# A change to a kernel

A Trainium2 kernel in raw Bass. Each change is traced through the code before it is run; then its result is given, and at the end why.

## The inputs

From the reference program:

~~~python
D_MODEL = 1024
BATCH = 1
SEQ = 256
DEPTH = 2
D_A = 512
CONV_WIDTH = 3
H_B = 4
DK_B = 128
DV_B = 128
D_BK = H_B * DK_B
D_BV = H_B * DV_B
HGRN_CHUNK = 16
G_C = 4
GC_CH = 128
D_C = G_C * GC_CH
SGU_CHUNK = 128
D_FF = 2816
N_EXPERTS = 8
TOP_K = 2
D_FF_EXPERT = 2816
N_DENSE = (DEPTH + 1) // 2
N_MOE = DEPTH // 2
N_IN = 3 * D_A + 2 * D_BK + 2 * D_BV + 2 * D_C + 3 * D_MODEL
EPS = 1e-6
LB_FLOOR = 1e-30
kernel_name = "hybrid_conv_hgrn2_gmlp_moe_adaln"
_drawn_inputs = setup_inputs
def setup_inputs(seed: int = 0) -> dict:
    key = jax.random.key(seed)
    ks = jax.random.split(key, 32)
    f32 = jnp.float32
    def nrm(k, shape, scale):
        return jax.random.normal(k, shape, f32) * scale
    return {
        "x": nrm(ks[0], (BATCH, SEQ, D_MODEL), 1.0),
        "c": nrm(ks[1], (BATCH, D_MODEL), 1.0),
        "ada_w": nrm(ks[2], (DEPTH, D_MODEL, 6 * D_MODEL), D_MODEL ** -0.5),
        "ada_b": nrm(ks[3], (DEPTH, 6 * D_MODEL), 0.02),
        "norm_mix_w": 1.0 + nrm(ks[4], (DEPTH, D_MODEL), 0.02),
        "norm_ffn_w": 1.0 + nrm(ks[5], (DEPTH, D_MODEL), 0.02),
        "w_in": nrm(ks[6], (DEPTH, D_MODEL, N_IN), D_MODEL ** -0.5),
        "conv_w": nrm(ks[7], (DEPTH, CONV_WIDTH, D_A), CONV_WIDTH ** -0.5),
        "hgrn_lb_logits": nrm(ks[8], (DEPTH, D_BK), 0.5),
        "hgrn_norm_w": 1.0 + nrm(ks[9], (DEPTH, D_BV), 0.02),
        "sgu_norm_w": 1.0 + nrm(ks[10], (DEPTH, D_C), 0.02),
        "sgu_w": nrm(ks[11], (DEPTH, G_C, SGU_CHUNK, SGU_CHUNK), SGU_CHUNK ** -0.5),
        "sgu_b": 1.0 + nrm(ks[12], (DEPTH, G_C, SGU_CHUNK), 0.1),
        "w_br_a": nrm(ks[13], (DEPTH, D_A, D_MODEL), D_A ** -0.5),
        "w_br_b": nrm(ks[14], (DEPTH, D_BV, D_MODEL), D_BV ** -0.5),
        "w_br_c": nrm(ks[15], (DEPTH, D_C, D_MODEL), D_C ** -0.5),
        "w_o": nrm(ks[16], (DEPTH, D_MODEL, D_MODEL), D_MODEL ** -0.5),
        "ffn_w1": nrm(ks[17], (N_DENSE, D_MODEL, D_FF), D_MODEL ** -0.5),
        "ffn_w3": nrm(ks[18], (N_DENSE, D_MODEL, D_FF), D_MODEL ** -0.5),
        "ffn_w2": nrm(ks[19], (N_DENSE, D_FF, D_MODEL), D_FF ** -0.5),
        "moe_router_w": nrm(ks[20], (N_MOE, D_MODEL, N_EXPERTS), D_MODEL ** -0.5),
        "moe_router_b": nrm(ks[21], (N_MOE, N_EXPERTS), 0.01),
        "moe_w1": nrm(ks[22], (N_MOE, N_EXPERTS, D_MODEL, D_FF_EXPERT), D_MODEL ** -0.5),
        "moe_w3": nrm(ks[23], (N_MOE, N_EXPERTS, D_MODEL, D_FF_EXPERT), D_MODEL ** -0.5),
        "moe_w2": nrm(ks[24], (N_MOE, N_EXPERTS, D_FF_EXPERT, D_MODEL), D_FF_EXPERT ** -0.5),
        "final_norm_w": 1.0 + nrm(ks[25], (D_MODEL,), 0.02),
    }
def setup_inputs(seed=0):
    import zlib
    import numpy as np
    out = dict(_drawn_inputs(seed))
    spreads = {}
    factors = {'hgrn_lb_logits': 3.821,
     'hgrn_norm_w': 14.009,
     'sgu_norm_w': 17.71,
     'moe_router_b': 33.455,
     'final_norm_w': 7.944,
     'norm_ffn_w': 3.29}
    for name, (base, spread) in spreads.items():
        noise = np.random.default_rng([zlib.crc32(name.encode()), seed]).standard_normal(out[name].shape)
        drawn = base * np.exp(spread * noise) if base else spread * noise
        out[name] = __import__('jax').numpy.asarray(drawn.astype(out[name].dtype))
    for name, factor in factors.items():
        out[name] = (out[name] * factor).astype(out[name].dtype)
    return out
~~~

## The kernel

This version passes the check below. Parts that the changes do not touch are left out, as marked.

~~~python
from contextlib import ExitStack
import concourse.bass as bass
from concourse import mybir
P = 128
F32 = mybir.dt.float32
F32R = mybir.dt.float32r
I32 = mybir.dt.int32
U32 = mybir.dt.uint32
U8 = mybir.dt.uint8
ALU = mybir.AluOpType
ACT = mybir.ActivationFunctionType
AX_X = mybir.AxisListType.X
T = 256
TT = T // P
D = 1024
KD = D // P
HB = 4
FF = 2816
NF = FF // P
NE = 8
DEPTH = 2
# ... lines 22 to 24 left out
CAP = 104
# ... lines 26 to 35 left out
PIECE = 1024
# ... lines 37 to 39 left out
NPC = HID + NF
RAW = 11
# ... lines 42 to 44 left out
NADA = 6 * DEPTH
ADA_ORDER = [0, 1, 2, 3, 4, 5, 6, 7, 11, 8, 9, 10]
FFN_ADA = [5, 6, 7, 11]
FFN_TAKE = [4, 4] + [3] * 8 + [0]
# ... lines 49 to 57 left out
def unit_plan():
    plan = [(("x", j), "A") for j in range(4)] + [(("vec", 0), "A")]
    for l in range(DEPTH):
# ... lines 61 to 68 left out
        if l == 0:
            plan += [(("ffn", j), "D") for j in range(NF)]
    plan += [("logits", "D"), ("rank", "D")]
    plan += [(("htok", j), "A") for j in range(4)] + [(("xtok", j), "A") for j in range(4)]
    plan += [(("g2", j), "A") for j in range(2)] + [("sel0", "gates")]
    return plan
def event_plan():
    plan = []
# ... lines 77 to 83 stand in the diff
        plan += [((l, "norm2"), "A")]
        if l == 0:
            plan += [(("ada", s), "D") for s in FFN_ADA]
            plan += [("down0", "D"), ("down1", "D")]
    plan += [("gather0", "tokens")]
    return plan
UNITS = unit_plan()
EVENTS = event_plan()
UNIT_AT = {k: n for n, (k, _) in enumerate(UNITS)}
EVENT_AT = {k: n for n, (k, _) in enumerate(EVENTS)}
def unit_signals():
    used = direct = 0
    signal = {}
    for key, _ in UNITS:
# ... lines 98 to 101 left out
        elif kind in HEAD_GROUPS or kind in ("gatea", "gateb", "gatec"):
            used += 2
            signal[key] = ("used", used, used)
        else:
            direct += 1
            signal[key] = ("direct", direct, used)
    return signal, used
SIGNAL, NSPLIT = unit_signals()
USED0 = NSPLIT + 1
def dense_pieces():
    sections = iter(ADA_ORDER)
    out = []
# ... lines 114 to 120 stand in the diff
                out += [("split", "w_in", l, q * 256, COLS[g], 512) for q in range(4)]
            else:
                out += [("split", "w_in", l, q * 512, COLS[g] + 256 * j, 256) for j in range(2) for q in range(2)]
        for b in BRANCHES:
            gates = [("split", "w_in", l, q * 512, GATE0[b] + 256 * j, 256) for j in range(4) for q in range(2)]
            if b == BRANCHES[0]:
                out += gates + section()
# ... lines 128 to 132 left out
        if l == 0:
            ada = sum((section() for _ in FFN_ADA), [])
            for pair in range(NF // 2):
                out += [("split", w, 0, q * 512, 256 * pair, 256) for w in ("ffn_w1", "ffn_w3") for q in range(2)]
                out += ada[:FFN_TAKE[pair]]
                ada = ada[FFN_TAKE[pair]:]
            assert not ada
            out += [(("down", f), "ffn_w2", 0, f * P, 0, PIECE) for f in range(NF)]
    assert next(sections, None) is None
    return out
PIECES = dense_pieces()
# ... lines 144 to 151 stand in the diff
def low_owners():
    count = {"V": 0, "G": 0}
    out = []
    for n in range(NSPLIT):
        who = "G" if heads_piece(n) or n % 2 else "V"
        count[who] += 1
# ... lines 158 to 160 left out
def emptied(plan, upto, who):
    return sum(1 for _, w in plan[:upto + 1] if w == who)
def program(nc, x, c, ada_w, ada_b, norm_mix_w, norm_ffn_w, w_in, conv_w, lb_logits, hgrn_norm_w,
# ... lines 164 to 166 left out
    with ExitStack() as ctx:
        def sb(name, shape, dt=F32):
            return ctx.enter_context(nc.sbuf_tensor(name, shape, dt))
        def sem(name):
            return ctx.enter_context(nc.semaphore(name))
        psU = [ctx.enter_context(nc.psum_tensor(f"psU{i}", [P, 512], F32)) for i in range(4)]
        psA = [ctx.enter_context(nc.psum_tensor(f"psA{i}", [P, 512], F32)) for i in range(4)]
        T_BANKS = [psA[2 * (EVENT_AT["gather0"] % 2) + j] for j in range(2)]
        Y_BANKS = [psA[2 * ((EVENT_AT["gather0"] + 1) % 2) + j] for j in range(2)]
        raw = sb("raw", [P, RAW, PIECE])
        split = sb("split", [P, SPL, 2, PIECE], F32R)
        with ExitStack() as dense:
            hS = dense.enter_context(nc.sbuf_tensor("hS", [P, 2, KD, T], F32R))
# ... lines 180 to 185 stand in the diff
        work = sb("work", [P, 10, 1024])
        sc = sb("sc", [P, 3, HB, P])
        masks = sb("masks", [P, NLEV - 1, P], U8)
        wT = sb("wT", [P, DEPTH, HB, P])
        sgub = sb("sgub", [P, DEPTH, HB, P])
        vecs = sb("vecs", [P, NA_ROWS + NB_ROWS])
        mod = sb("mod", [P, DEPTH, 48])
        wm = sb("wm", [P, DEPTH, 2, KD])
        cact = sb("cact", [P, KD])
        lbs = sb("lbs", [P, DEPTH, 3, HB])
        ident = sb("ident", [P, P])
        ones = sb("ones", [P, P])
        tri = sb("tri", [P, P])
        rstd = sb("rstd", [P, T])
# ... lines 200 to 214 left out
        FB, KB, QB, GB, QT, KT, ITOK, AB, AC, AH = (work[:, j, :] for j in range(10))
        VTOK, UB, GS, YB, OSQ, OSD = AB, AC, KB, FB, KT, QT
# ... lines 217 to 222 left out
        xtok = work[:, 2:4, :]
        oacc = work[:, 4:6, :]
        ye = work[:, 6, :]
        scf = sc[:, :, :, :].rearrange("p a b c -> p (a b c)")
        gwT = scf[:, 0:2 * T].rearrange("p (a t) -> p a t", t=T)
        sel = scf[:, 2 * T:2 * T + 4 * CAP].rearrange("p (a t s) -> p a t s", a=2, t=TT)
# ... lines 229 to 236 stand in the diff
        s_fw = sem("finalw_loaded")
# ... lines 238 to 243 stand in the diff
        s_unit = sem("unit_ready")
        s_uA = sem("act_unit_emptied")
        s_uD = sem("dve_unit_emptied")
        s_ev = sem("event_ready")
        s_eA = sem("act_event_emptied")
        s_eD = sem("dve_event_emptied")
        s_cact = sem("cact_ready")
        s_lbsig = sem("lb_sigmoid_ready")
        s_mod = sem("modulation_ready")
        s_sq = sem("squares_ready")
        s_r = sem("rstd_ready")
        s_xr = sem("normed_chunk_ready")
        s_hh = sem("h_high_ready")
        s_h = sem("h_low_ready")
        s_a = sem("act_step")
# ... lines 259 to 274 left out
        s_raw = [sem(f"piece{i}_loaded") for i in range(RAW)]
# ... lines 276 to 309 left out
        def _(sp):
            xr = x[0].rearrange("(t p) d -> p t d", p=P)
            sp.dma_start(xrow, xr).then_inc(s_x, 16)
            tensors = {"ada_w": ada_w, "w_in": w_in, "w_o": w_o, "ffn_w1": ffn_w1, "ffn_w3": ffn_w3, "ffn_w2": ffn_w2,
                       "w_br_a": w_br_a, "w_br_b": w_br_b, "w_br_c": w_br_c}
            ordinal = {pos: n for n, pos in enumerate(SPLIT_POS)}
            ada_n = {pos: n for n, pos in enumerate(ADA_POS)}
            def released(pos):
                use = PIECES[pos][0]
                if use == "split":
                    who, count = LOW[ordinal[pos]]
# ... lines 321 to 326 stand in the diff
                    sp.wait_ge(s_down, use[1] + 1)
                else:
                    sp.wait_ge(s_ev, EVENT_AT["down1"] + 1)
            for pos, (_, name, l, row, col, cols) in enumerate(PIECES):
                if pos >= RAW:
                    released(pos - RAW)
                k = PIECE // cols
                src = tensors[name][l, row:row + k * P, col:col + cols].rearrange("(k p) n -> p k n", p=P)
                sp.dma_start(raw[:, pos % RAW, :].rearrange("p (k n) -> p k n", k=k), src) \
                    .then_inc(s_raw[pos % RAW], 16)
# ... lines 337 to 346 left out
            def load_piece(n, k, src):
                slot = (RAW0 + n) % RAW
                sp.dma_start(raw[:, slot, :].rearrange("p (k n) -> p k n", k=k), src).then_inc(s_raw[slot], 16)
            def first_pieces(i, e):
                for n, (k, src) in enumerate(item_sources(e)[:RAW]):
                    sp.lower_ap(src)
                    who, count = low_part(NPC - RAW + n)
                    sp.wait_ge(s_lo[who], (i - 1) * LOWS[who] + (LOW0[who] + count))
                    load_piece(n, k, src)
            def other_pieces(i, e):
                for n, (k, src) in list(enumerate(item_sources(e)))[RAW:]:
                    sp.lower_ap(src)
                    who, count = low_part(n - RAW)
                    sp.wait_ge(s_lo[who], i * LOWS[who] + (LOW0[who] + count))
# ... lines 361 to 368 left out
            sp.wait_ge(s_items, 1)
# ... lines 370 to 375 left out
            sp.wait_ge(s_fin, 2)
            sp.dma_start(out[0].rearrange("(t p) d -> p t d", p=P), oacc).then_inc(s_out, 16)
            sp.wait_ge(s_out, 16)
        @block.gpsimd
        def _(pool):
            step = 0
            def link(ins):
                nonlocal step
                step += 1
                ins.then_inc(s_pool, 1)
                pool.wait_ge(s_pool, step)
# ... lines 387 to 430 left out
        def _(pe):
            units, events, pieces, direct = [0], [0], [0], [0]
            def open_unit(key):
                n = units[0]
                assert UNITS[n][0] == key, (key, UNITS[n])
                if n >= 4:
                    who = UNITS[n - 4][1]
                    pe.wait_ge(s_uA if who == "A" else s_uD, emptied(UNITS, n - 4, who))
                units[0] += 1
                return psU[n % 4]
            def open_event(key):
                n = events[0]
                assert EVENTS[n][0] == key, (key, EVENTS[n])
                if n >= 2:
                    who = EVENTS[n - 2][1]
                    pe.wait_ge(s_eA if who == "A" else s_eD, emptied(EVENTS, n - 2, who))
                events[0] += 1
                return psA[2 * (n % 2)], psA[2 * (n % 2) + 1]
            def mm(o, a, b, start, stop):
                return pe.matmul(o, a, b, start=start, stop=stop, skip_group_check=True)
            def next_split():
                n = pieces[0]
                pieces[0] += 1
                who, count = LOW[n]
                pe.wait_ge(s_lo[who], count)
                return split[:, n % SPL, 0, :], split[:, n % SPL, 1, :]
            def next_direct():
                pos = DIRECT_POS[direct[0]]
                direct[0] += 1
                pe.wait_ge(s_raw[pos % RAW], 16 * (pos // RAW + 1))
# ... lines 461 to 467 left out
            def project(key, chunk=None):
                for j in range(2):
                    bank = open_unit(key(j))
                    for q in range(2):
                        w = next_split()
                        for m in range(2):
                            for kk in range(4):
                                if chunk and j == 0 and m == 0:
                                    chunk(4 * q + kk)
                                last = tile(bank[:, m * T:(m + 1) * T], w, 4 * q + kk, kk * 256 + m * P,
                                            q == 0 and m == 0 and kk == 0, q == 1 and kk == 3)
                        last.then_inc(s_used, 1)
                    yield j
            def project_rows(key):
                banks = [open_unit(key(tt)) for tt in range(TT)]
                for q in range(4):
                    w = next_split()
                    for tt in range(TT):
                        for kk in range(2):
                            for wp, hp in ((0, 0), (1, 0), (0, 1)):
                                last = mm(banks[tt][:, :], hS[:, hp, 2 * q + kk, tt * P:(tt + 1) * P],
                                          w[wp][:, kk * 512:(kk + 1) * 512], (q, kk, wp, hp) == (0, 0, 0, 0),
                                          (q, kk, hp) == (3, 1, 1))
                    last.then_inc(s_used, 1)
# ... lines 492 to 508 stand in the diff
                else:
                    pe.wait_ge(s_qk, l * (NLEV - 1) + j)
                banks = open_event((l, "lev", j))
                ks, qs = (KB, QB) if j == 0 else (KT, QT)
                for tt in range(TT if j < NLEV - 1 else 1):
                    for h in range(HB):
# ... lines 515 to 517 left out
                last.then_inc(s_ev, 1)
            def sgu_mix(l):
                pe.wait_ge(s_uD, emptied(UNITS, UNIT_AT[(l, "v", 1)], "D"))
                banks = open_event((l, "sgu"))
# ... lines 522 to 526 left out
                last.then_inc(s_ev, 1)
            def attend(l):
                pe.wait_ge(s_eD, emptied(EVENTS, EVENT_AT[(l, "lev", NLEV - 1)], "D"))
                pe.wait_ge(s_uA, emptied(UNITS, UNIT_AT[(l, "i", 1)], "A"))
                banks = open_event((l, "o"))
# ... lines 532 to 538 left out
                last.then_inc(s_ev, 1)
            def head_stat(l):
                pe.wait_ge(s_osq, l + 1)
                banks = open_event((l, "ostat"))
                for j in range(2):
                    last = mm(banks[j][:, :], ones[:, :], OSQ[:, j * 512:(j + 1) * 512], True, True)
                last.then_inc(s_ev, 1)
# ... lines 546 to 553 stand in the diff
                lev = 0
                for g in HEAD_GROUPS:
                    rows = g in ("i", "v")
                    run = project_rows(lambda j: (l, g, j)) if rows else \
                        project(lambda j: (l, g, j), chunk if g == "f" else None)
                    for j in run:
# ... lines 560 to 575 stand in the diff
                    for j in range(4):
                        bank = open_unit((l, "y" + b, j))
                        ws = ws or [next_direct() for _ in range(4)]
                        for m in range(2):
                            for k in range(4):
                                col = (2 * j + m) * P
                                last = mm(bank[:, m * T:(m + 1) * T], ws[k][:, col:col + P],
# ... lines 583 to 602 left out
            def dense_ffn():
                for pair in range(NF // 2):
                    banks = [open_unit(("ffn", 2 * pair + m)) for m in range(2)]
                    for which in range(2):
                        for q in range(2):
                            w = next_split()
                            for m in range(2):
                                for kk in range(4):
                                    k = 4 * q + kk
                                    if pair == 0 and which == 0 and m == 0 and k % 2 == 0:
                                        pe.wait_ge(s_h, 4 + k // 2 + 1)
# ... lines 614 to 618 left out
                for key in ("down0", "down1"):
                    banks = open_event(key)
# ... lines 621 to 624 left out
                for f in range(NF):
                    w = next_direct()
                    if f % 2 == 0:
                        pe.wait_ge(s_uD, emptied(UNITS, UNIT_AT[("ffn", f + 1)], "D"))
# ... lines 629 to 678 left out
            for key, src in (("htok", merged), ("xtok", xT)):
                for j in range(4):
                    bank = open_unit((key, j))
                    tt, half = j // 2, j % 2
# ... lines 683 to 702 left out
            def scatter(j):
                tt, half = j // 2, j % 2
# ... lines 705 to 714 left out
            with pe.Fori(0, n_items) as i:
                def piece(n, stationary, outs):
                    who, count = low_part(n)
# ... lines 718 to 775 left out
        def _(act):
            step = [0]
            def link(ins):
                step[0] += 1
                ins.then_inc(s_a, 1)
                act.wait_ge(s_a, step[0])
            split_now = [0]
            def high_parts(upto):
                for n in range(split_now[0], min(upto, NSPLIT)):
                    pos = SPLIT_POS[n]
                    act.wait_ge(s_raw[pos % RAW], 16 * (pos // RAW + 1))
                    if n >= SPL:
                        act.wait_ge(s_used, n - SPL + 1)
                    copy(split[:, n % SPL, 0, :], raw[:, pos % RAW, :]).then_inc(s_hi, 1)
                split_now[0] = max(split_now[0], min(upto, NSPLIT))
            def unit(key):
                kind, count, used = SIGNAL[key]
# ... lines 793 to 799 left out
                act.wait_ge(s_used if kind == "used" else s_unit, count)
                return psU[UNIT_AT[key] % 4]
            def event(key):
                n = EVENT_AT[key]
                act.wait_ge(s_ev, n + 1)
                return psA[2 * (n % 2)], psA[2 * (n % 2) + 1]
            def copy(o, i):
                return act.activation(o, i, ACT.Copy)
            for dst, src in stacks:
                act.dma_start(dst, src).then_inc(s_small, 16)
            act.wait_ge(s_x, 16)
            for dst, src in more_small:
                act.dma_start(dst, src).then_inc(s_more, 16)
            for j in range(4):
                copy(xT[:, 2 * j:2 * j + 2, :].rearrange("p a b -> p (a b)"), unit(("x", j))[:, :]).then_inc(s_uA, 1)
            copy(vecs[:, :], unit(("vec", 0))[:, 0:NA_ROWS + NB_ROWS]).then_inc(s_uA, 1)
            act.wait_ge(s_uA, 5)
# ... lines 817 to 854 stand in the diff
                norm(l, 0)
                for g in HEAD_GROUPS:
                    for j in range(2):
                        if g == "ah":
                            continue
                        bank = unit((l, g, j))
                        if g == "f":
                            act.activation(half(FB, j), bank[:, :], ACT.Sigmoid)
                            act.activation(half(KB, j), bank[:, :], ACT.Sigmoid, scale=-1.0).then_inc(s_uA, 1)
                        elif g in ("q", "g"):
                            act.activation(sig[:, j, :], bank[:, :], ACT.Sigmoid).then_inc(s_sig, 1)
                        elif g == "v":
                            link(act.activation(sig[:, 2 + j, :], bank[:, :], ACT.Square, accum_out=vst[:, j:j + 1]))
                            std(vst[:, 2 + j:3 + j], vst[:, j:j + 1], 512).then_inc(s_vst, 1)
                        else:
                            if g == "u" and j == 0:
# ... lines 871 to 876 stand in the diff
                for n, b in enumerate(BRANCHES):
                    for j in range(4):
                        bank = unit((l, "gate" + b, j))
                        if n == 0:
                            act.wait_ge(s_uD, emptied(UNITS, UNIT_AT[(l, "g", 1)], "D"))
                        elif n == 1:
                            act.wait_ge(s_uD, emptied(UNITS, UNIT_AT[(l, "ya", j)], "D"))
# ... lines 884 to 893 stand in the diff
                bank = unit(("ffn", f))
                act.activation(sig[:, f % 4, 0:T], bank[:, 0:T], ACT.Sigmoid).then_inc(s_sig, 1)
            mixer(1)
            act.wait_ge(s_prob, 1)
            act.activation(cur[:, 2:4], cur[:, 0:2], ACT.Sigmoid)
            act.activation(cur[:, 4:6], cur[:, 0:2], ACT.Sigmoid, scale=-1.0).then_inc(s_prob, 1)
            for key, dst in (("htok", htok), ("xtok", xtok)):
                for j in range(4):
                    copy(dst[:, j // 2, (j % 2) * 512:(j % 2 + 1) * 512], unit((key, j))[:, :]).then_inc(s_uA, 1)
            for j in range(2):
                copy(g2bc[:, j * 512:(j + 1) * 512], unit(("g2", j))[:, :]).then_inc(s_uA, 1)
# ... lines 905 to 915 left out
            with act.Fori(0, n_items) as i:
# ... lines 917 to 921 left out
                def tiles_high(g):
                    tiles = GROUPS[g]
                    act.wait_ge(s_turn, i * len(GROUPS) + (g + 1))
                    copy(hidE[:, 0, tiles[0]:tiles[-1] + 1, :].rearrange("p a b -> p (a b)"),
                         T_BANKS[g % 2][:, 0:len(tiles) * CAP]).then_inc(s_hhi, 1)
                for n in range(NPC):
                    pos = RAW0 + n
                    act.wait_ge(s_raw[pos % RAW], i * (16 * NPC // RAW) + 16 * (pos // RAW + 1))
                    act.wait_ge(s_used, i * NPC + (USED0 + n - SPL + 1))
                    copy(split[:, (NSPLIT + n) % SPL, 0, :], raw[:, pos % RAW, :]).then_inc(s_hi, 1)
# ... lines 932 to 944 left out
            for tt in range(TT):
                act.wait_ge(s_fst, tt + 1)
                act.activation(work[:, 8 + tt, :], oacc[:, tt, :], ACT.Square, accum_out=vst[:, tt:tt + 1]).then_inc(s_a, 1)
                step[0] += 1
                act.wait_ge(s_a, step[0])
                std(vst[:, 2 + tt:3 + tt], vst[:, tt:tt + 1], D).then_inc(s_vst, 1)
        @block.vector
        def _(dve):
            step = [0]
            def link(ins):
                step[0] += 1
                ins.then_inc(s_v, 1)
            def settle():
                dve.wait_ge(s_v, step[0])
            split_now = [0]
            def low_parts(upto):
                for n in range(split_now[0], min(upto, NSPLIT)):
                    if LOW[n][0] == "V":
                        dve.wait_ge(s_hi, n + 1)
                        TTN(split[:, n % SPL, 1, :], raw[:, SPLIT_POS[n] % RAW, :],
                            split[:, n % SPL, 0, :].bitcast(F32), ALU.subtract).then_inc(s_lo["V"], 1)
                split_now[0] = max(split_now[0], min(upto, NSPLIT))
            def unit(key):
                kind, count, used = SIGNAL[key]
# ... lines 969 to 975 stand in the diff
                dve.wait_ge(s_used if kind == "used" else s_unit, count)
                return psU[UNIT_AT[key] % 4]
            def unit_done(key):
                dve.wait_ge(s_uD, emptied(UNITS, UNIT_AT[key], "D"))
            def event(key):
                n = EVENT_AT[key]
                dve.wait_ge(s_ev, n + 1)
                return psA[2 * (n % 2)], psA[2 * (n % 2) + 1]
            TTN, TS, STT = dve.tensor_tensor, dve.tensor_scalar, dve.scalar_tensor_tensor
# ... lines 985 to 1003 left out
            TTN(lbs[:, 1, 1, :], vecs[:, LB_ROW + HB:LB_ROW + 2 * HB], vecs[:, LB_ROW:LB_ROW + HB],
                ALU.subtract).then_inc(s_lbsig, 1)
            link(dve.memset(lbs[:, 0, 1, :], 1.0))
            link(dve.memset(lbs[:, 0, 2, :], LB_FLOOR))
            dve.wait_ge(s_cact, 2)
            link(TS(lbs[:, 1, 0, :], lbs[:, 1, 0, :], 0.0, 1.0, ALU.max, ALU.min))
            settle()
            link(TS(lbs[:, 1, 1, :], lbs[:, 1, 0, :], -1.0, 1.0, ALU.mult, ALU.add))
# ... lines 1012 to 1027 stand in the diff
                dst = mod[:, l, 8 * part:8 * part + 8]
                TTN(dst, bank[:, 0:KD], vecs[:, ADA_B + 8 * s:ADA_B + 8 * s + 8], ALU.add).then_inc(s_eD, 1)
                if part in (1, 4):
                    second = part // 4
                    dve.wait_ge(s_eD, emptied(EVENTS, EVENT_AT[("ada", s)], "D"))
                    w = BV + (NFFN if second else NMIX) + KD * l
                    STT(wm[:, l, second, :], dst, 1.0, vecs[:, w:w + KD], ALU.add, ALU.mult).then_inc(s_mod, 1)
# ... lines 1035 to 1048 stand in the diff
                h = 2 ** (j - 1)
                F, G, q, k, qt, kt = (b.rearrange("p (n c h) -> p n c h", c=2, h=h) for b in (FB, GB, QB, KB, QT, KT))
                if j > 1:
                    dve.wait_ge(s_ev, EVENT_AT[(l, "lev", j - 1)] + 1)
                settle()
                if j == 1:
                    link(dve.tensor_copy(kt[:, :, 0, :], k[:, :, 0, :]))
# ... lines 1056 to 1068 left out
            def keep_scores(l, j):
                banks = event((l, "lev", j))
                if j == 0:
                    dve.wait_ge(s_sc, l + 1)
                else:
                    dve.wait_ge(s_eD, emptied(EVENTS, EVENT_AT[(l, "lev", j - 1)], "D"))
                if j == NLEV - 1:
                    ins = dve.tensor_copy(sc[:, 2, :, :].rearrange("p h t -> p (h t)"), banks[0][:, :])
                else:
                    m = masks[:, j:j + 1, :].to_broadcast([P, HB, P])
                    for tt in range(TT):
                        ins = dve.copy_predicated(sc[:, tt, :, :], m, banks[tt][:, :].rearrange("p (h t) -> p h t", h=HB))
                ins.then_inc(s_eD, 1)
            def gated(l, g, j, dst):
                bank = unit((l, g, j))
                dve.wait_ge(s_sig, SIG0[l] + {"q": 0, "g": 2}[g] + j + 1)
                TTN(half(dst, j), sig[:, j, :], bank[:, :], ALU.mult).then_inc(s_uD, 1)
            SIG0 = [0, 4 + NF]
            def turn_gating():
                for l in range(DEPTH):
                    bank = unit(("wt", l))
                    for g in range(HB):
                        ins = TTN(wT[:, l, g, :], bank[:, g * P:(g + 1) * P], tri[:, :], ALU.mult)
                    ins.then_inc(s_uD, 1)
            def mixer(l):
# ... lines 1094 to 1104 stand in the diff
                settle()
                link(dve.memset(GB, 1.0))
                for h in range(HB):
                    dve.wait_ge(s_uA, emptied(UNITS, UNIT_AT[(l, "f", h // 2)], "A"))
                    o = slice(h * T, (h + 1) * T)
                    link(TS(FB[:, o], FB[:, o], lbs[:, l, 1, h:h + 1], lbs[:, l, 2, h:h + 1], ALU.mult, ALU.add))
# ... lines 1111 to 1120 left out
                for j in range(2):
                    bank = unit((l, "ah", j))
                    dve.wait_ge(s_uA, emptied(UNITS, UNIT_AT[(l, "ac", j)], "A"))
                    TTN(half(AC, j), half(AC, j), bank[:, :], ALU.mult).then_inc(s_uD, 1)
# ... lines 1125 to 1142 left out
                for j in range(2):
# ... lines 1144 to 1146 left out
                    settle()
                    if j == 0:
                        dve.wait_ge(s_y, 3 * l + 1)
                    TS(half(VTOK, j), bank[:, :], vst[:, 4 + j:5 + j], None, ALU.mult).then_inc(s_uD, 1)
                    if j == 0:
                        prepare(l, 8)
# ... lines 1153 to 1159 stand in the diff
                    ins = STT(YB[:, g * T:(g + 1) * T].rearrange("p (n t) -> p n t", n=TT),
                              banks[g // 2][:, (g % 2) * T:(g % 2 + 1) * T].rearrange("p (n t) -> p n t", n=TT),
                              vecs[:, w:w + 1], sgub[:, l, g:g + 1, :].to_broadcast([P, TT, P]), ALU.mult, ALU.add)
                    if g < HB - 1:
                        link(ins)
                ins.then_inc(s_eD, 1)
# ... lines 1166 to 1179 stand in the diff
                link(TTN(half(YB, 0), half(OSD, 0), banks[0][:, :], ALU.mult))
                TTN(half(YB, 1), half(OSD, 1), banks[1][:, :], ALU.mult).then_inc(s_eD, 1)
                settle()
                dve.wait_ge(s_eD, emptied(EVENTS, EVENT_AT[(l, "o")], "D"))
                unit_done((l, "g", 1))
                for h in range(HB):
                    w = BV + HNW + HB * l + h
# ... lines 1187 to 1197 stand in the diff
                        if n == 0:
                            TTN(m, sig[:, j, :], bank[:, :], ALU.mult).then_inc(s_uD, 1)
                        else:
                            TTN(sig[:, j, :], sig[:, j, :], bank[:, :], ALU.mult).then_inc(s_uD, 1)
                            unit_done((l, "y" + b, j))
                            if n == 2:
                                dve.wait_ge(s_mg, 8 * l + j + 1)
                            TTN(m, m, sig[:, j, :], ALU.add).then_inc(s_mg, 1)
                    if n < 2:
                        modulate(6 * l + 2 + n)
                dve.wait_ge(s_eD, emptied(EVENTS, EVENT_AT[("ada", 6 * l + 2)], "D"))
                for j in range(4):
                    bank = unit((l, "wo", j))
                    for m in range(2):
                        ch = 2 * j + m
                        ins = STT(xT[:, ch, :], bank[:, m * T:(m + 1) * T], mod[:, l, 16 + ch:17 + ch], xT[:, ch, :],
                                  ALU.mult, ALU.add)
                        if m:
                            ins.then_inc(s_uD, 1)
# ... lines 1217 to 1226 left out
            for f in range(NF):
# ... lines 1228 to 1231 left out
                TTN(hidden0[:, f, :], sig[:, f % 4, 0:T], bank[:, T:2 * T], ALU.mult).then_inc(s_uD, 1)
# ... lines 1233 to 1240 left out
            dve.wait_ge(s_eD, emptied(EVENTS, EVENT_AT[("ada", 11)], "D"))
            for e in range(2):
                banks = event(f"down{e}")
                for m in range(4):
                    ch = 4 * e + m
                    ins = STT(xT[:, ch, :], banks[m // 2][:, (m % 2) * T:(m % 2 + 1) * T],
                              mod[:, 0, 40 + ch:41 + ch], xT[:, ch, :], ALU.mult, ALU.add)
                    if m == 3:
                        ins.then_inc(s_eD, 1)
# ... lines 1250 to 1252 left out
            dve.wait_ge(s_eD, emptied(EVENTS, EVENT_AT["down1"], "D"))
# ... lines 1254 to 1297 left out
            while shift < NO:
                dst = 4 if src == 3 else 3
# ... lines 1300 to 1321 left out
            def select(row, last):
# ... lines 1323 to 1334 left out
                for tt in range(TT):
                    link(TS(sel[:, 0, tt, :], slots[:, :], cur[:, 4 + tt:5 + tt], None, ALU.is_equal))
                    ins = TS(sel[:, 1, tt, :], slots[:, :], cur[:, 4 + tt:5 + tt], cur[:, tt:tt + 1],
# ... lines 1338 to 1341 left out
            for ch in range(KD):
                ins = TS(g2col[:, ch * P:(ch + 1) * P], ones[:, :], mod[:, 1, 40 + ch:41 + ch], None, ALU.mult)
# ... lines 1344 to 1357 left out
            before = step[0]
            STEPS = len(GROUPS) + 9
            with dve.Fori(0, n_items) as i:
# ... lines 1361 to 1367 left out
                def hidden_rows(g):
                    width = len(GROUPS[g]) * P
                    one = psU[2 * (g % 2)][0:CAP, 0:width]
# ... lines 1371 to 1453 left out
~~~

## The check

Each version is built for the chip and then run in the instruction-level simulator with its race detector on. The run must end, and the outputs must be finite and agree with the reference within bounds. A version can fail by a data race, a semaphore race, a deadlock, NaN or inf, wrong values, a read of memory that it has not written, or a refusal by the build. The simulator fills memory that was never written with NaN and refuses most reads of bytes that still belong to an earlier tile.

## Change 1, to the kernel above

~~~diff
--- before.py
+++ after.py
@@ -77,7 +77,7 @@
     for l in range(DEPTH):
         plan += [((l, "norm1"), "A")]
         if l == 0:
-            plan += [(("ada", 0), "D"), (("ada", 1), "D")]
+            plan += [(("ada", 1), "D"), (("ada", 0), "D")]
         plan += [((l, "lev", j), "D") for j in range(NLEV)]
         plan += [((l, "sgu"), "D"), ((l, "o"), "D"), ((l, "ostat"), "A")]
         plan += [(("ada", 6 * l + s), "D") for s in (2, 3, 4)]
@@ -114,7 +114,8 @@
     def section():
         s = next(sections)
         return [(("ada", k), "ada_w", s // 6, k * P, (s % 6) * D, PIECE) for k in range(KD)]
-    out += section() + section()
+    for zero, one in zip(section(), section()):
+        out += [zero, (("mod", one[0][1]),) + one[1:]]
     for l in range(DEPTH):
         for g in HEAD_GROUPS:
             if g in ("i", "v"):
@@ -144,8 +145,10 @@
 RAW0 = len(PIECES)
 SPLIT_POS = [pos for pos, p in enumerate(PIECES) if p[0] == "split"]
 ADA_POS = [pos for pos, p in enumerate(PIECES) if p[0][0] == "ada"]
+MOD_POS = [pos for pos, p in enumerate(PIECES) if p[0][0] == "mod"]
+ADA_DONE = {s: KD * (n + 1) for n, s in enumerate(s for s in ADA_ORDER if s != 1)}
 DIRECT_POS = [pos for pos, p in enumerate(PIECES) if p[0][0] in ("direct", "down")]
-assert len(SPLIT_POS) == NSPLIT and len(ADA_POS) == NADA * KD
+assert len(SPLIT_POS) == NSPLIT and len(ADA_POS) == (NADA - 1) * KD
 def heads_piece(n):
     per = 4 * (len(HEAD_GROUPS) + 2 * len(BRANCHES))
     return n % (per + 2 * NF) < 4 * len(HEAD_GROUPS)
@@ -180,6 +183,7 @@
             merged = dense.enter_context(nc.sbuf_tensor("merged", [P, KD, T], F32))
         hidE = sb("hidE", [P, 2, NF, CAP], F32R)
         xE = sb("xE", [P, 2, KD, CAP], F32R)
+        sb("spare", [P, max(3 * KD * T - 2 * (NF + KD) * CAP, 0) + 2])
         adacc = sb("adacc", [P, D])
         xT = sb("xT", [P, KD, T])
         sig = sb("sig", [P, 4, 512])
@@ -229,8 +233,6 @@
         g2bc = work[:, 7, :]
         g2col = work[:, 8, :]
         fwbc = adacc[:, :]
-        def acc(s):
-            return work[:, 9, :] if s == 1 else adacc[:, :]
         s_small = sem("small_loaded")
         s_x = sem("x_loaded")
         s_more = sem("later_small_loaded")
@@ -238,6 +240,7 @@
         s_out = sem("out_stored")
         s_down = sem("down_piece_used")
         s_afree = sem("ada_products")
+        s_mpc = sem("mod_piece_used")
         s_pool = sem("pool_step")
         s_const = sem("constants_ready")
         s_masks = sem("masks_ready")
@@ -321,6 +324,9 @@
                     sp.wait_ge(s_lo[who], count)
                 elif use[0] == "ada":
                     sp.wait_ge(s_afree, ada_n[pos] + 1)
+                elif use[0] == "mod":
+                    last = use[1] == KD - 1
+                    sp.wait_ge(s_ev if last else s_mpc, EVENT_AT[("ada", 1)] + 1 if last else use[1] + 1)
                 elif use[0] == "direct":
                     sp.wait_ge(s_unit, SIGNAL[use[1]][1])
                 elif use[1] < NF - 1:
@@ -492,17 +498,28 @@
                     if q % 2:
                         yield q // 2
             def norm_stat(key, count):
-                pe.wait_ge(s_sq, count)
                 bank, _ = open_event(key)
                 for k in range(KD):
-                    last = mm(bank[:, 0:T], ones[:, :], merged[:, k, :], k == 0, k == KD - 1)
+                    if k % 2 == 0:
+                        pe.wait_ge(s_sq, 4 * (count - 1) + k // 2 + 1)
+                    last = mm(bank[:, 0:T], ones[:, :], sig[:, k // 2, (k % 2) * T:(k % 2 + 1) * T],
+                              k == 0, k == KD - 1)
                 last.then_inc(s_ev, 1)
             def ada_sum(s):
-                pe.wait_ge(s_afree, KD * (ADA_ORDER.index(s) + 1))
+                pe.wait_ge(s_afree, ADA_DONE[s])
                 bank, _ = open_event(("ada", s))
                 for k in range(KD):
-                    last = mm(bank[:, k:k + 1], acc(s)[:, k * P:(k + 1) * P], ones[:, 0:1], True, True)
+                    last = mm(bank[:, k:k + 1], adacc[:, k * P:(k + 1) * P], ones[:, 0:1], True, True)
                 last.then_inc(s_ev, 1)
+            def ada_direct():
+                bank, _ = open_event(("ada", 1))
+                pe.wait_ge(s_afree, 1)
+                for k, pos in enumerate(MOD_POS):
+                    pe.wait_ge(s_raw[pos % RAW], 16 * (pos // RAW + 1))
+                    for m in range(KD):
+                        last = mm(bank[:, m:m + 1], raw[:, pos % RAW, m * P:(m + 1) * P], cact[:, k:k + 1],
+                                  k == 0 and m == 0, k == KD - 1)
+                    last.then_inc(s_mpc if k < KD - 1 else s_ev, 1)
             def level(l, j):
                 if j == 0:
                     pe.wait_ge(s_uD, emptied(UNITS, UNIT_AT[(l, "q", 1)], "D"))
@@ -546,8 +563,8 @@
             def mixer(l):
                 norm_stat((l, "norm1"), 2 * l + 1)
                 if l == 0:
-                    for s in range(2):
-                        ada_sum(s)
+                    ada_direct()
+                    ada_sum(0)
                 def chunk(k):
                     if k % 2 == 0:
                         pe.wait_ge(s_h, 8 * l + k // 2 + 1)
@@ -560,16 +577,17 @@
                         if lev < NLEV and (g, j) not in NO_LEVEL:
                             level(l, lev)
                             lev += 1
-                        if (g, j) == ("g", 0):
+                        if (g, j) == ("u", 0):
                             sgu_mix(l)
                             attend(l)
+                        if (g, j) == ("g", 0):
+                            head_stat(l)
                     if l == 0 and g == "q":
                         turn_gating()
                 for n, b in enumerate(BRANCHES):
                     for gg in range(2):
-                        for j in project(lambda j: (l, "gate" + b, 2 * gg + j)):
-                            if b == "a" and gg == 0 and j == 0:
-                                head_stat(l)
+                        for _ in project(lambda j: (l, "gate" + b, 2 * gg + j)):
+                            pass
                     src = {"a": AH, "c": UB, "b": YB}[b]
                     pe.wait_ge(s_y, 3 * l + {"a": 1, "c": 2, "b": 3}[b])
                     ws = None
@@ -817,38 +835,30 @@
             act.activation(cact[:, :], vecs[:, C_ROW:C_ROW + KD], ACT.Sigmoid).then_inc(s_cact, 1)
             act.wait_ge(s_lbsig, 1)
             act.activation(lbs[:, 1, 0, :], lbs[:, 1, 1, :], ACT.Sigmoid).then_inc(s_cact, 1)
-            act.wait_ge(s_uA, 5)
             def std(o, i, n):
                 return act.activation(o, i, ACT.Sqrt, scale=1.0 / n, bias=eps[:, :])
             def norm(l, second):
                 used = SIGNAL[l, "wo", 3][2] if second else SIGNAL["ffn", NF - 1][2] if l else 0
                 if used:
                     high_parts(used + 4)
-                if second:
-                    act.wait_ge(s_uD, emptied(UNITS, UNIT_AT[(l, "wo", 3)], "D"))
-                elif l:
-                    act.wait_ge(s_eD, emptied(EVENTS, EVENT_AT["down1"], "D"))
-                act.activation(merged[:, :, :].rearrange("p a b -> p (a b)"),
-                               xT[:, :, :].rearrange("p a b -> p (a b)"), ACT.Square).then_inc(s_sq, 1)
+                for j in range(4):
+                    if second:
+                        act.wait_ge(s_uD, emptied(UNITS, UNIT_AT[(l, "wo", j)], "D"))
+                    elif l and j % 2 == 0:
+                        act.wait_ge(s_eD, emptied(EVENTS, EVENT_AT[f"down{j // 2}"], "D"))
+                    act.activation(sig[:, j, :], xT[:, 2 * j:2 * j + 2, :].rearrange("p a b -> p (a b)"),
+                                   ACT.Square).then_inc(s_sq, 1)
                 bank, _ = event((l, "norm2" if second else "norm1"))
                 std(rstd[:, :], bank[:, 0:T], D).then_inc(s_eA, 1)
-                act.wait_ge(s_mod, 2 * l + 1 + second)
                 high_parts(used + SPL)
                 for k in range(KD):
                     act.wait_ge(s_xr, KD * (2 * l + second) + k + 1)
                     sh = 24 * second + k
-                    ins = act.activation(merged[:, k, :], merged[:, k, :], ACT.Identity,
-                                         scale=wm[:, l, second, k:k + 1], bias=mod[:, l, sh:sh + 1])
-                    if (l, second) == (1, 1):
-                        if k % 2:
-                            ins.then_inc(s_hh, 1)
-                        continue
-                    step[0] += 1
-                    ins.then_inc(s_a, 1)
+                    experts = (l, second) == (1, 1)
+                    dst = merged[:, k, :] if experts else hS[:, 0, k, :]
+                    ins = act.activation(dst, merged[:, k, :], ACT.Identity, bias=mod[:, l, sh:sh + 1])
                     if k % 2:
-                        act.wait_ge(s_a, step[0])
-                        copy(hS[:, 0, k - 1:k + 1, :].rearrange("p a b -> p (a b)"),
-                             merged[:, k - 1:k + 1, :].rearrange("p a b -> p (a b)")).then_inc(s_hh, 1)
+                        ins.then_inc(s_hh, 1)
             def half(buf, j):
                 return buf[:, j * 512:(j + 1) * 512]
             def mixer(l):
@@ -871,6 +881,10 @@
                                 act.wait_ge(s_y, 3 * l + 1)
                             copy(half({"ab": AB, "ac": AC, "i": ITOK, "u": UB}[g], j), bank[:, :]).then_inc(s_uA, 1)
                         if (g, j) == ("g", 0):
+                            banks = event((l, "ostat"))
+                            std(half(OSD, 0), banks[0][:, :], P)
+                            std(half(OSD, 1), banks[1][:, :], P).then_inc(s_eA, 1)
+                        if (g, j) == ("u", 0):
                             banks = event((l, "o"))
                             act.activation(half(OSQ, 0), banks[0][:, :], ACT.Square)
                             act.activation(half(OSQ, 1), banks[1][:, :], ACT.Square).then_inc(s_osq, 1)
@@ -884,10 +898,6 @@
                         else:
                             act.wait_ge(s_mg, 8 * l + j + 1)
                         act.activation(sig[:, j, :], bank[:, :], ACT.Sigmoid).then_inc(s_uA, 1)
-                        if n == 0 and j == 0:
-                            banks = event((l, "ostat"))
-                            std(half(OSD, 0), banks[0][:, :], P)
-                            std(half(OSD, 1), banks[1][:, :], P).then_inc(s_eA, 1)
                 norm(l, 1)
             mixer(0)
             for f in range(NF):
@@ -969,7 +979,7 @@
                 upto = used + AHEAD - 1
                 if key[0] == "ffn":
                     upto = min(upto, SIGNAL["ffn", NF - 1][2])
-                elif key[1] == "yb":
+                elif key[1] == "yb" or (key[1] == "ya" and key[2] < 3):
                     upto = used
                 if used:
                     low_parts(upto)
@@ -1012,16 +1022,17 @@
             link(TS(lbs[:, 1, 2, :], lbs[:, 1, 0, :], LB_FLOOR, None, ALU.max))
             settle()
             def product(s, k):
-                n = KD * ADA_ORDER.index(s) + k
+                n = ADA_DONE[s] - KD + k
                 pos = ADA_POS[n]
                 dve.wait_ge(s_raw[pos % RAW], 16 * (pos // RAW + 1))
                 if k == 0:
                     if s > 1:
-                        dve.wait_ge(s_ev, EVENT_AT[("ada", ADA_ORDER[ADA_ORDER.index(s) - 1])] + 1)
-                    TS(acc(s), raw[:, pos % RAW, :], cact[:, 0:1], None, ALU.mult).then_inc(s_afree, 1)
+                        before = [t for t in ADA_ORDER if t != 1]
+                        dve.wait_ge(s_ev, EVENT_AT[("ada", before[before.index(s) - 1])] + 1)
+                    TS(adacc[:, :], raw[:, pos % RAW, :], cact[:, 0:1], None, ALU.mult).then_inc(s_afree, 1)
                 else:
                     dve.wait_ge(s_afree, n)
-                    STT(acc(s), raw[:, pos % RAW, :], cact[:, k:k + 1], acc(s), ALU.mult, ALU.add).then_inc(s_afree, 1)
+                    STT(adacc[:, :], raw[:, pos % RAW, :], cact[:, k:k + 1], adacc[:, :], ALU.mult, ALU.add).then_inc(s_afree, 1)
             def modulate(s):
                 l, part = s // 6, s % 6
                 bank, _ = event(("ada", s))
@@ -1035,14 +1046,23 @@
             def norm(l, second):
                 dve.wait_ge(s_eA, emptied(EVENTS, EVENT_AT[(l, "norm2" if second else "norm1")], "A"))
                 link(dve.reciprocal(rstd[:, :], rstd[:, :]))
+                dve.wait_ge(s_mod, 2 * l + 1 + second)
                 settle()
                 for k in range(KD):
-                    TTN(merged[:, k, :], xT[:, k, :], rstd[:, :], ALU.mult).then_inc(s_xr, 1)
+                    STT(merged[:, k, :], xT[:, k, :], wm[:, l, second, k:k + 1], rstd[:, :], ALU.mult,
+                        ALU.mult).then_inc(s_xr, 1)
             def norm_low(l, second):
-                for k in range(0, KD, 2):
-                    dve.wait_ge(s_hh, 4 * (2 * l + second) + k // 2 + 1)
-                    TTN(hS[:, 1, k:k + 2, :], merged[:, k:k + 2, :], hS[:, 0, k:k + 2, :].bitcast(F32),
-                        ALU.subtract).then_inc(s_h, 1)
+                for k in range(KD):
+                    if k % 2 == 0:
+                        dve.wait_ge(s_hh, 4 * (2 * l + second) + k // 2 + 1)
+                        dve.wait_ge(s_xr, KD * (2 * l + second) + k + 2)
+                    sh = 24 * second + k
+                    ins = STT(hS[:, 1, k, :], merged[:, k, :], mod[:, l, sh:sh + 1], hS[:, 0, k, :].bitcast(F32),
+                              ALU.add, ALU.subtract)
+                    if k % 2:
+                        ins.then_inc(s_h, 1)
+                    else:
+                        link(ins)
             def half(buf, j):
                 return buf[:, j * 512:(j + 1) * 512]
             def prepare(l, j):
@@ -1094,11 +1114,9 @@
                 if l == 0:
                     for k in range(KD):
                         product(0, k)
+                    modulate(1)
+                    modulate(0)
                     norm(l, 0)
-                    for k in range(KD):
-                        product(1, k)
-                    for s in range(2):
-                        modulate(s)
                 else:
                     norm(l, 0)
                 norm_low(l, 0)
@@ -1153,7 +1171,6 @@
                     keep_scores(l, 7 + j)
                 settle()
                 dve.wait_ge(s_qk, (l + 1) * (NLEV - 1))
-                gated(l, "g", 0, GS)
                 banks = event((l, "sgu"))
                 for g in range(HB):
                     w = BV + SNW + HB * l + g
@@ -1166,14 +1183,15 @@
                 dve.wait_ge(s_eD, emptied(EVENTS, EVENT_AT[(l, "sgu")], "D"))
                 dve.wait_ge(s_uA, emptied(UNITS, UNIT_AT[(l, "u", 1)], "A"))
                 TTN(UB, UB, YB, ALU.mult).then_inc(s_y, 1)
-                gated(l, "g", 1, GS)
-                def ada_section(n):
+                def ada_section(n, ks=range(KD)):
                     gates = SIGNAL[(l, "gate" + BRANCHES[n], 0)][2] - 2
-                    for k in range(KD):
+                    for k in ks:
                         low_parts(gates + k + 1)
                         product(6 * l + 2 + n, k)
+                gated(l, "g", 0, GS)
                 dve.wait_ge(s_eA, emptied(EVENTS, EVENT_AT[(l, "ostat")], "A"))
                 link(dve.reciprocal(OSD, OSD))
+                gated(l, "g", 1, GS)
                 settle()
                 dve.wait_ge(s_y, 3 * l + 2)
                 banks = event((l, "o"))
@@ -1187,11 +1205,13 @@
                     o = slice(h * T, (h + 1) * T)
                     ins = STT(YB[:, o], YB[:, o], vecs[:, w:w + 1], GS[:, o], ALU.mult, ALU.mult)
                 ins.then_inc(s_y, 1)
-                ada_section(0)
+                ada_section(0, range(4))
                 for n, b in enumerate(BRANCHES):
                     if n:
                         ada_section(n)
                     for j in range(4):
+                        if n == 0:
+                            ada_section(n, [4 + j])
                         bank = unit((l, "y" + b, j))
                         dve.wait_ge(s_uA, emptied(UNITS, UNIT_AT[(l, "gate" + b, j)], "A"))
                         m = merged[:, 2 * j:2 * j + 2, :].rearrange("p a b -> p (a b)")
~~~

### Trace

1. The diff in order.
 - Event plan: `("ada", 1)` now precedes `("ada", 0)` (psA banks, `s_ev`, `s_eD`).
 - Pieces: sections 0 and 1 interleave; section 1 becomes `("mod", k)`.
 - `MOD_POS`, `ADA_DONE` and a new assert.
 - `spare` in SBUF.
 - `acc` removed; `s_mpc` added; SP release for `mod`.
 - `norm_stat` reads `sig`; `ada_sum` reads `adacc`; new `ada_direct`.
 - PE: `sgu_mix`/`attend` move to `("u", 0)`, `head_stat` to `("g", 0)`.
 - ACT: squares go to `sig`, `hS` is written directly, the `s_mod` wait is gone, `o` and `ostat` reads move.
 - DVE: `ya` lookahead, `product`, `norm`, `norm_low`, start order, `gated` placement, section 0 of the products split 4 + 4.

2. Pieces and counts. `zip(section(), section())` evaluates s=0, then s=1. Positions 0,2,..,14 are `ada` 0..7 and 1,3,..,15 are `mod` 0..7. `ADA_POS` has 11*8 = 88 entries, matching the assert. `ADA_DONE` is 0:8, 2:16, 3:24, up to 88. `n = ADA_DONE[s] - KD + k` gives 0..7 for s=0 and 8..15 for s=2, in line with `ada_n[pos] + 1`. `MOD_POS[7]` is 15. The total length is unchanged, so `RAW0` and the `s_raw` counts hold.

3. Ring of 11. Pos 11 waits for pos 0 (`s_afree` 1), pos 12 for mod 0 (`s_mpc` 1), pos 24 for mod 6 (`s_mpc` 7), pos 26 for mod 7 (`s_ev` 2). PE increments `s_mpc` for k=0..6 and `s_ev` at k=7, after `norm1` gave 1, so `s_ev` 2 means exactly the last read. No overwrite under a reader.

4. `ada_direct` arithmetic. Eight columns of psA[2] accumulate over k, with `start` only at k=0, m=0. The Trainium skill's PSUM page says that first matmul clears the whole bank's bits per quadrant and a later one overwrites where the bit is clear. So m=1..7 at k=0 overwrite, and k=1..7 add. Both operands are F32 in SBUF, the output is one column. Is `cact` finished? `pe.wait_ge(s_afree, 1)` follows product(0,0), itself behind DVE's waits on `s_cact` 2 and `settle()`. The line that finishes `cact` is left out, but the product reads the same value.

5. Events. Indices: norm1 0, ada1 1, ada0 2, lev0 3. `ada_sum(0)` opens event 2 and waits `s_eA` 1, the ACT `std` that emptied psA[0]. lev0 waits `s_eD` 1, which `modulate(1)` gives first; lev1 waits 2. `modulate(1)` itself waits `emptied(...)` = 1 before building `wm`. DVE calls 1 then 0, matching. `product(2, 0)` waits `s_ev` 3, when `ada_sum(0)` has read `adacc`.

6. ACT no longer waits on `s_mod`. Can it read `mod[:, 0, 0:8]` early? `modulate(0)`'s add ends only in `s_eD`. After it DVE issues the reciprocal with `link`, settles, then the STTs that raise `s_xr`. The Trainium skill calls VectorE's queue strict FIFO and warns that a same-engine read directly behind a write needs a wait or an intervening op. ACT waits `s_xr`, raised on completion of an instruction later than the add with a completed reciprocal between. `norm_low` reads `mod` behind `s_xr` too. For norm2 and layer 1, section 3, 6 or 9 precedes the `s_eD` wait of section 4, 7 or 10, whose STT raises `s_mod`, which DVE waits on. Ordered.

7. Squares in `sig`. ACT raises `s_sq` 4 per norm; PE waits `4*(count-1) + k//2 + 1`: 1..4, then 5..8, up to 16. k=5 reads `sig[:, 2, T:2T]`, holding channel 5. For l=1, j=0 and 1 wait for down0 (channels 0..3), j=2 and 3 for down1. For norm2 and layer 1, old `sig` readers are DVE ffn or branch ops ahead of the `down` or `wo` writes in its queue. The next `sig` writes by ACT follow `event(norm)`. For norm2, unit `wo` j covers channels 2j, 2j+1.

8. Values. `(x*wm)*rstd`, then Identity plus bias gives the high part; low is `(merged + mod) - high`. This is the former decomposition. DVE waits `s_hh` for the pair and `s_xr` `k+2` for both chunks. The (1,1) case writes `merged` in place and keeps 4 `s_hh`. For norm2 and layer 1, `merged` is free when DVE writes it: `wo` 3 or down1 preceded the statistics.

9. `spare`: 3*8*256 = 6144 against 2*30*104 = 6240, so `max` is 0 and the tensor is 2 floats, 8 bytes per partition. Growth is tiny; `SPL` is left out, so no total.

10. Moved heads. Do the events still open in plan order? All levels must precede `u` 0. `HEAD_GROUPS` and `NO_LEVEL` are left out. DVE's `keep_scores(l, 7 + j)` in the `v` loop, ahead of `sgu`, fits levels 7 and 8 beside `v`, and the level call stands before the `("u", 0)` test. Nothing printed contradicts it.

11. Cycle at the heads? ACT after `u` 0 waits for `o`. PE needs `s_uD` of v1 and `s_eD` of lev8, neither behind ACT's later work. DVE now reaches `sgu` without `gated(g, 0)`. ACT copies u1, then at g0 raises `s_sig` and waits for `ostat`; PE `head_stat` needs `s_osq` (given) and `sgu` emptied, which DVE does before touching g0. Head pieces have their low parts from Pool, not DVE. DVE then gates g0, takes ostat, gates g1; ACT's gatea waits `s_uD` for g1. `OSQ`=KT and `OSD`=QT are written after `o`, behind all levels on PE. `GS`=KB is written after `s_qk`. No circle.

12. Split ada products. Let gate a begin at g0: gates g0..g0+7, ada g0+8..g0+15, branch weights presumably g0+16..g0+19. The last weight needs release of g0+8, the first product, done in `range(4)`. Product 4 at g0+12 needs g0+1's low part, produced by `low_parts(gates + 4)`. `unit(ya, 0)` has `upto = used`, exactly the 8 gate lows, so DVE does not wait for later gate pieces whose slots are still held by products 5..7. At ya3 all eight are done and lookahead resumes. The printed PE lines run straight from the gates to `open_unit((l, "y" + b, j))`; no `ada_sum` stands before ya0. Its call is in left-out lines; a call after the four units meets `s_afree` 16.

13. Weighing. No certain fault appears. The riskiest new access is ACT's bias read of `mod[:, 0, 0:8]` without `s_mod`, closed by `act.wait_ge(s_xr, ...)` behind DVE's reciprocal and `settle()`. The split products come next, closed by `upto = used` for `ya` below 3. Residual risk lies in the left-out level slots and SBUF total. The forecast is a pass.

Verdict before the run: it passes the check (chance of passing: 82 in 100).

### Result

The version passed the check.

## Why change 1 passed

A near version deadlocked:

~~~text
DeadlockException: Deadlock detected!
simulate(): machine quiescent with 18 timeline(s) still parked — deadlock:
  core 0 I-1863: parked on SemWait { wait: SyncWait { sync_type: semaphore, id: 153, ant_name: Some("act_high_parts"), wait_mode: sem_ge_imm, wait_value: Some(48), wait_reg: None }, receive_overhead_ns: 35 }
  core 0 I-195: parked on SemWait { wait: SyncWait { sync_type: semaphore, id: 106, ant_name: Some("ada_products"), wait_mode: sem_ge_imm, wait_value: Some(14), wait_reg: None }, receive_overhead_ns: 0 }
[cut]
~~~

From that version to this one:

~~~diff
--- before.py
+++ after.py
@@ -980,5 +980,5 @@
                 if key[0] == "ffn":
                     upto = min(upto, SIGNAL["ffn", NF - 1][2])
-                elif key[1] == "yb":
+                elif key[1] == "yb" or (key[1] == "ya" and key[2] < 3):
                     upto = used
                 if used:
~~~

The riskiest place is the split of section 2's products. `ada_section(0, range(4))` runs four, then `ada_section(n, [4 + j])` runs one before each `unit((l, "ya", j))`. The section's pieces 5 to 7 therefore still hold raw slots when `ya` 0 is opened. The line that keeps this right is `elif key[1] == "yb" or (key[1] == "ya" and key[2] < 3):` with `upto = used`. VectorE then asks only for low parts of gate pieces already needed.

The near version lacked it, so `upto = used + AHEAD - 1` made VectorE wait for later split pieces. Its message fits. SP is parked on `ada_products` at 14, which is `ada_n[pos] + 1` for product 13, section 2's k=5. Thirteen products done means k=4 had just run, so VectorE was likely in `unit` for `ya` 0. The later pieces need slots that SP frees only after product 13, and product 13 stands behind that wait.

The other wait, `act_high_parts` at 48, is for split piece 47. An odd piece belongs to "G", so that waiter is likely Pool, and VectorE's own wait is likely in the cut part. The deciding rule comes from the code: an engine must not wait for a load whose slot its own later instruction frees.

The trace in hindsight. Step 12 decided it: "`upto = used`, exactly the 8 gate lows", with slots "still held by products 5..7". The near version's message confirms that danger.

One false statement, in step 12: "needs g0+1's low part, produced by `low_parts(gates + 4)`". The first gate piece has an even number, so g0+1 holds an odd piece and `low_owners` gives it to "G". VectorE's `low_parts` skips it and Pool produces it.

Step 12 also presumed the branch weights' places. Step 10 rested on the left-out `HEAD_GROUPS` and `NO_LEVEL`, step 9 on `SPL`, and step 4 on the line that finishes `cact`. The pass settles the event order, the space and those waits for the simulator; the chip was not run.

To carry over. When a change delays the work that frees ring slots past a wait on the same engine, check how far that wait looks ahead, and whether any piece it asks for needs a slot freed only by the delayed work.
